# A change to a kernel

A Trainium2 kernel in Tile for eight cores. Each change is traced through the code before it is run; then its result is given, and at the end why.

## The inputs

From the reference program:

~~~python
D_MODEL = 2048
BATCH = 1
SEQ = 256
DEPTH = 1
N_MEM = 256
WIDTH_A = D_MODEL
WIDTH_B = D_MODEL
MIX_WIDTH = WIDTH_A + WIDTH_B
HEAD_DIM = 128
N_HEADS_B = WIDTH_B // HEAD_DIM
CONV_WIDTH_A = 3
CONV_WIDTH_B = 4
LRU_C = 8.0
XATTN_HEADS = 4
XATTN_HEAD_DIM = D_MODEL // XATTN_HEADS
IN_COLS = 4 * WIDTH_A + 2 * WIDTH_B
RMS_EPS = 1e-6
kernel_name = "hymba_shortconv_rglru_memxattn"
_drawn_inputs = setup_float32
def setup_float32(seed: int = 0) -> dict:
    key = jax.random.key(0)
    ks = jax.random.split(key, 24)
    f32 = jnp.float32
    nrm = lambda k, shape, scale: jax.random.normal(k, shape, f32) * scale
    a_base = jax.random.uniform(ks[10], (DEPTH, WIDTH_B), f32, 0.9, 0.999)
    return {
        "x": nrm(ks[0], (BATCH, SEQ, D_MODEL), 1.0),
        "mem": nrm(ks[1], (BATCH, N_MEM, D_MODEL), 1.0),
        "norm_mix_g": 1.0 + nrm(ks[2], (DEPTH, D_MODEL), 0.02),
        "w_in": nrm(ks[3], (DEPTH, D_MODEL, IN_COLS), D_MODEL ** -0.5),
        "conv_a_w": nrm(ks[4], (DEPTH, CONV_WIDTH_A, WIDTH_A), CONV_WIDTH_A ** -0.5),
        "conv_a_b": nrm(ks[5], (DEPTH, WIDTH_A), 0.01),
        "conv_b_w": nrm(ks[6], (DEPTH, CONV_WIDTH_B, WIDTH_B), CONV_WIDTH_B ** -0.5),
        "conv_b_b": nrm(ks[7], (DEPTH, WIDTH_B), 0.01),
        "w_rgate": nrm(ks[8], (DEPTH, N_HEADS_B, HEAD_DIM, HEAD_DIM), HEAD_DIM ** -0.5),
        "b_rgate": nrm(ks[9], (DEPTH, WIDTH_B), 0.01),
        "w_igate": nrm(ks[11], (DEPTH, N_HEADS_B, HEAD_DIM, HEAD_DIM), HEAD_DIM ** -0.5),
        "b_igate": nrm(ks[12], (DEPTH, WIDTH_B), 0.01),
        "lru_lambda": jnp.log(a_base) - jnp.log1p(-a_base),
        "w_out": nrm(ks[13], (DEPTH, MIX_WIDTH, D_MODEL), MIX_WIDTH ** -0.5),
        "norm_x_g": 1.0 + nrm(ks[14], (DEPTH, D_MODEL), 0.02),
        "norm_mem_g": 1.0 + nrm(ks[15], (DEPTH, D_MODEL), 0.02),
        "w_q": nrm(ks[16], (DEPTH, D_MODEL, D_MODEL), D_MODEL ** -0.5),
        "w_kv": nrm(ks[17], (DEPTH, D_MODEL, 2 * D_MODEL), D_MODEL ** -0.5),
        "w_o": nrm(ks[18], (DEPTH, D_MODEL, D_MODEL), D_MODEL ** -0.5),
        "norm_f_g": 1.0 + nrm(ks[19], (D_MODEL,), 0.02),
    }
def setup_float32(seed=0):
    import zlib
    import numpy as np
    out = dict(_drawn_inputs(seed))
    spreads = {}
    factors = {'norm_mix_g': 3.364,
     'conv_a_b': 43.589,
     'conv_b_b': 57.664,
     'b_rgate': 64.0,
     'b_igate': 64.0,
     'norm_x_g': 28.575,
     'norm_mem_g': 27.149,
     'norm_f_g': 8.526}
    for name, (base, spread) in spreads.items():
        noise = np.random.default_rng([zlib.crc32(name.encode()), seed]).standard_normal(out[name].shape)
        drawn = base * np.exp(spread * noise) if base else spread * noise
        out[name] = __import__('jax').numpy.asarray(drawn.astype(out[name].dtype))
    for name, factor in factors.items():
        out[name] = (out[name] * factor).astype(out[name].dtype)
    return out
def setup_inputs():
    return {k: jnp.asarray(v).astype(jnp.bfloat16) for k, v in setup_float32(0).items()}
~~~

## The kernel

This version passes the check below.

~~~python
import concourse.bass as bass
from concourse import mybir
from concourse.replica_groups import get_cc_xor_peer_info
BF = mybir.dt.bfloat16
F16 = mybir.dt.float16
F32 = mybir.dt.float32
ACT = mybir.ActivationFunctionType
ALU = mybir.AluOpType
AX = mybir.AxisListType
ET = mybir.EngineType
ALL = ("core_a", "core_b", "hbm")
RG = [list(range(8))]
YS = 1.0 / 64.0
EPS = 1e-6
def input_shard_spec():
    return {
        "mem": (None, ALL, None),
        "conv_a_w": (None, None, ALL),
        "conv_a_b": (None, ALL),
        "conv_b_w": (None, None, ALL),
        "conv_b_b": (None, ALL),
        "w_rgate": (None, ALL, None, None),
        "b_rgate": (None, ALL),
        "w_igate": (None, ALL, None, None),
        "b_igate": (None, ALL),
        "lru_lambda": (None, ALL),
        "norm_x_g": (None, ALL),
        "w_q": (None, None, ALL),
        "w_o": (None, None, ALL),
        "norm_f_g": (ALL,),
    }
def kernel(tc, ins, outs):
    nc = tc.nc
    out = outs[0]
    V, S, G, T = nc.vector, nc.scalar, nc.gpsimd, nc.tensor
    with tc.sbuf_pool(name="sb", bufs=1) as sb, tc.sbuf_pool(name="wp", bufs=7) as wp, tc.tile_pool(
        name="ps", bufs=8, space=bass.MemoryType.PSUM
    ) as pp:
        def st(shape, dt, name):
            return sb.tile(shape, dt, name=name)
        def bank(shape, dt, name):
            return pp.tile(shape, dt, name=name, tag="bank")
        xt = sb.tile([128, 2, 2048], BF, name="xt", tag="x8")
        xT = sb.tile([128, 16, 256], F16, name="xT", tag="xT")
        xo = st([128, 2, 256], BF, "xo")
        memr = st([32, 2048], BF, "memr")
        mnr = st([32, 2048], F16, "mnr")
        mTs = st([128, 16, 32], F16, "mTs")
        mT = st([128, 8, 16, 32], F16, "mT")
        mc = st([128, 16, 8, 32], F16, "mc")
        wi = [wp.tile([128, 16, 256], BF, name="wi%d" % g, tag="w8") for g in range(6)]
        wo4 = st([128, 4, 2048], BF, "wout")
        wk = wp.tile([128, 16, 256], BF, name="wk", tag="w8")
        wq = wp.tile([128, 16, 256], BF, name="wq", tag="w8")
        wv = wp.tile([128, 16, 256], BF, name="wv", tag="w8")
        wo = wp.tile([128, 16, 256], BF, name="wo", tag="w8")
        rg = st([128, 2, 128], BF, "rgw")
        ig = st([128, 2, 128], BF, "igw")
        grow = st([16, 128], BF, "grow")
        mgrow = st([16, 128], BF, "mgrow")
        prow = st([48, 128], BF, "prow")
        gpr = st([128, 16], F32, "gpr")
        prm = st([128, 48], F32, "prm")
        gfb = st([128, 256], BF, "gfb")
        idb = st([128, 128], BF, "idb")
        idbs = st([128, 128], BF, "idbs")
        idh = st([128, 128], F16, "idh")
        idf = st([128, 128], F32, "idf")
        onf = st([128, 128], F32, "onf")
        one = st([128, 1], F32, "one")
        eps1 = st([128, 1], F32, "eps1")
        eps2 = st([128, 1], F32, "eps2")
        warm = st([128, 512], BF, "warm")
        ra = [st([128, 8, 256], F16, "ra%d" % t) for t in range(2)]
        rh = [st([128, 8, 2, 128], F16, "rh%d" % t) for t in range(2)]
        rs = [st([128, 8, 1], F32, "rs%d" % t) for t in range(2)]
        rp = [st([128, 2, 128], F16, "rp%d" % t) for t in range(2)]
        rk = st([128, 2, 256], F16, "rk")
        ro0 = [st([128, 8, 128], F16, "ro0%d" % j) for j in range(2)]
        ro1 = st([128, 8, 2, 128], F16, "ro1")
        rf = [st([128, 8, 130], F32, "rf%d" % t) for t in range(2)]
        shared = [mT[:]] + [b[:] for b in ra + rh + rs + rp + ro0 + rf + [rk, ro1]]
        cc_cm = tc.collective(replica_groups=RG, shared_outs=shared, sems=15)
        cc = cc_cm.__enter__()
        ms_cm = tc.manual_schedule(engines={ET.PE, ET.Activation, ET.DVE, ET.Pool, ET.SP})
        ms_cm.__enter__()
        G.memset(warm[:], 0.0)
        V.memset(onf[:], 1.0)
        G.affine_select(out=idf[:], in_=onf[:], compare_op=ALU.is_equal, fill=0.0, base=0,
                        pattern=[[-1, 128]], channel_multiplier=1)
        V.memset(one[:], 1.0)
        oneb = st([128, 1], BF, "oneb")
        V.memset(oneb[:], 1.0)
        V.memset(eps1[:], EPS)
        tiny = st([128, 1], F32, "tiny")
        V.memset(tiny[:], 1e-30)
        V.memset(eps2[:], EPS * YS * YS)
        V.tensor_copy(idb[:], idf[:])
        V.tensor_copy(idh[:], idf[:])
        V.tensor_scalar(idbs[:], idf[:], YS, None, ALU.mult)
        xbp = st([128, 2, 260], F32, "xbp")
        V.memset(xbp[:, :, 0:4], 0.0)
        cvp = st([128, 2, 260], F32, "cvp")
        V.memset(cvp[:, :, 0:4], 0.0)
        x0 = ins["x"][0].rearrange("(t p) d -> p t d", p=128)
        def xload(eng, c):
            eng.dma_start(out=xt[:, :, c * 512 : c * 512 + 512], in_=x0[:, :, c * 512 : c * 512 + 512])
        xload(nc.sync, 0)
        nc.sync.dma_start(out=grow[:], in_=ins["norm_mix_g"].rearrange("a (j p) -> (a j) p", p=128))
        xload(nc.sync, 1)
        xload(nc.sync, 2)
        S.preload_act_table_set("natural_log_exp_and_others")
        pida = S.partition_id()
        for c in range(0, 12, 4):
            if c == 8:
                xload(S, 3)
            S.dma_start(
                out=wi[0][:, c : c + 4, :],
                in_=ins["w_in"][0, c * 128 : c * 128 + 512, bass.ds(pida * 256 + 2048 * 4, 256)].rearrange(
                    "(k p) c -> p k c", p=128))
        PR = {}
        row = 0
        for name, n in (
            ("lru_lambda", 2), ("conv_b_w", 8), ("conv_b_b", 2), ("b_rgate", 2), ("b_igate", 2),
            ("conv_a_w", 6), ("conv_a_b", 2), ("norm_x_g", 2),
        ):
            PR[name] = row
            G.dma_start(
                out=prow[row : row + n, :],
                in_=ins[name].rearrange("a k (j p) -> (a k j) p", p=128)
                if len(ins[name].shape) == 3
                else ins[name].rearrange("a (j p) -> (a j) p", p=128),
            )
            row += n
        NP = row
        pid = nc.sync.partition_id()
        GO = [4, 5, 3, 2, 0, 1]
        chain = []
        def thr(ins_, depth=3):
            if len(chain) >= depth:
                tc.add_manual_dep(ins_.ins, chain[-depth].ins.name,
                                  mybir.DependencyInfo(mybir.DependencyClass.Sync, mybir.DependencyReason.DATA),
                                  reason="load window")
            chain.append(ins_)
            return ins_
        def after(ins_, trig):
            tc.add_manual_dep(ins_.ins, trig.ins.name,
                              mybir.DependencyInfo(mybir.DependencyClass.Sync, mybir.DependencyReason.DATA),
                              reason="send first")
        def wload(dst, src, c, step):
            return thr(nc.sync.dma_start(
                out=dst[:, c : c + step, :],
                in_=src[c * 128 : (c + step) * 128, :].rearrange("(k p) c -> p k c", p=128),
            ))
        def win(g):
            return ins["w_in"][0, :, bass.ds(pid * 256 + 2048 * g, 256)]
        wload(wi[0], win(GO[0]), 12, 4)
        for c in range(0, 16, 4):
            wload(wi[1], win(GO[1]), c, 4)
            if c == 4:
                nc.sync.dma_start(out=memr[:], in_=ins["mem"][0])
        nc.sync.dma_start(out=mgrow[:], in_=ins["norm_mem_g"].rearrange("a (j p) -> (a j) p", p=128))
        nc.sync.dma_start(out=rg[:], in_=ins["w_rgate"][0].rearrange("h i j -> i h j"))
        nc.sync.dma_start(out=ig[:], in_=ins["w_igate"][0].rearrange("h i j -> i h j"))
        for i in range(2, 6):
            for c in range(0, 16, 8):
                wload(wi[i], win(GO[i]), c, 8)
        xr = ins["x"][0, :, bass.ds(pid * 256, 256)]
        nc.sync.dma_start(out=xo[:], in_=xr.rearrange("(t p) d -> p t d", p=128))
        for h in (1, 0):
            for k in range(2):
                thr(nc.sync.dma_start(
                    out=wo4[:, 2 * h + k, :],
                    in_=ins["w_out"][0, bass.ds(pid * 256 + 2048 * h + 128 * k, 128), :],
                ))
        for c in (0, 8):
            wload(wk, ins["w_kv"][0, :, bass.ds(pid * 256, 256)], c, 8)
        nc.sync.dma_start(out=gfb[:], in_=ins["norm_f_g"].rearrange("(o d) -> o d", o=1).to_broadcast([128, 256]))
        def col(name, k=0, j=0, n=1):
            r = PR[name] + 2 * k + j
            return prm[:, r : r + n]
        wb = bank([128, 512], F32, "warmb")
        for i in range(3):
            T.matmul(wb[:], warm[:, 0:128], warm[:], start=i == 0, stop=i == 2)
        b0 = bank([128, 256], F32, "pj0a")
        b1 = bank([128, 256], F32, "pj0b")
        sq8 = st([128, 2, 4], F32, "sq8")
        junk = st([128, 512], BF, "junk")
        def proj0(c):
            for k in range(4 * c, 4 * c + 4):
                T.matmul(b0[:], wi[0][:, k, 0:128], xT[:, k, :], start=k == 0, stop=k == 15)
                T.matmul(b1[:], wi[0][:, k, 128:256], xT[:, k, :], start=k == 0, stop=k == 15)
        pps = bank([128, 48], BF, "pps")
        ssq = st([128, 2], F32, "ssq")
        lam = prm[:, PR["lru_lambda"] : PR["lru_lambda"] + 2]
        sp = st([128, 8], F32, "sp")
        for c in range(4):
            tps = {}
            for k in range(4 * c, 4 * c + 4):
                tps[k] = bank([128, 256], BF, "tp")
                for t in range(2):
                    T.transpose(tps[k][:, t * 128 : t * 128 + 128], xt[:, t, k * 128 : k * 128 + 128], idb[:])
            if c == 0:
                gps = bank([128, 16], BF, "gps")
                T.transpose(gps[:], grow[:], idb[:16, :16])
                V.tensor_copy(gpr[:], gps[:])
            for t in range(2):
                S.activation(junk[:], xt[:, t, c * 512 : c * 512 + 512], ACT.Square, accum_out=sq8[:, t, c : c + 1])
            for k in range(4 * c, 4 * c + 4):
                V.tensor_scalar(xT[:, k, :], tps[k][:], gpr[:, k : k + 1], None, ALU.mult)
            if c:
                proj0(c - 1)
        V.tensor_reduce(ssq[:], sq8[:], AX.X, ALU.add)
        def rsqrt(dst, src, eps, n):
            tmp = st([n, dst.shape[1]], F32, "rt%d" % nc.next_id())
            S.activation(tmp[:], src, ACT.Ln, scale=1.0 / 2048.0, bias=eps[:n, :])
            S.activation(dst, tmp[:], ACT.Exp, scale=-0.5)
        rx = st([128, 2], F32, "rx")
        rsqrt(rx[:], ssq[:], eps1, 128)
        msq = st([32, 4], F32, "msq")
        for c in range(4):
            S.activation(junk[:32, :], memr[:, c * 512 : c * 512 + 512], ACT.Square, accum_out=msq[:, c : c + 1])
        proj0(3)
        rbp = bank([128, 256], F32, "rbp")
        dgs = []
        for t in range(2):
            dg = st([128, 128], F32, "dg%d" % t)
            V.tensor_scalar(dg[:], idf[:], rx[:, t : t + 1], None, ALU.mult)
            dgs.append(dg)
        def pmm(b, i, j, ks):
            for k in ks:
                T.matmul(b, wi[i][:, k, j * 128 : j * 128 + 128], xT[:, k, :], start=k == 0, stop=k == 15)
        for t in range(2):
            T.matmul(rbp[:, t * 128 : t * 128 + 128], onf[:], dgs[t][:], start=True, stop=True)
        T.transpose(pps[:, :NP], prow[:NP, :], idb[:NP, :NP])
        g0 = bank([128, 256], F32, "pj1a")
        g1 = bank([128, 256], F32, "pj1b")
        for c in range(0, 16, 4):
            pmm(g0[:], 1, 0, range(c, c + 4))
            pmm(g1[:], 1, 1, range(c, c + 4))
        rb = st([128, 1, 256], F32, "rb")
        V.tensor_copy(rb[:, 0, :], rbp[:])
        V.tensor_copy(prm[:, :NP], pps[:, :NP])
        rbB = rb[:].to_broadcast([128, 2, 256])
        V.tensor_tensor(xbp[:, 0, 4:260], b0[:], rb[:, 0, :], ALU.mult)
        V.tensor_tensor(xbp[:, 1, 4:260], b1[:], rb[:, 0, :], ALU.mult)
        def proj(i):
            b = bank([128, 2, 256], F32, "pj%d" % i)
            for j in range(2):
                pmm(b[:, j, :], i, j, range(16))
            return b
        def gather(dst, src, sem, pat):
            inc = cc.remote_dma_broadcast_einops(dst, src, remote_sem=cc.sems[sem], repeat=pat)
            trig = cc.last_trigger
            cc.wait_inc(cc.sems[sem], inc, acquire=[dst])
            return trig
        xc = st([128, 2, 256], F32, "xc")
        xch = st([128, 2, 256], F16, "xch")
        for j in range(2):
            S.activation(xc[:, j, :], xbp[:, j, 1:257], ACT.Identity, scale=col("conv_b_w", 0, j), bias=col("conv_b_b", 0, j))
        mss = st([32, 1], F32, "mss")
        V.tensor_reduce(mss[:], msq[:], AX.X, ALU.add)
        V.tensor_scalar(sp[:, 0:2], lam, -1.0, None, ALU.mult)
        V.tensor_tensor(sp[:, 2:4], sp[:, 0:2], lam, ALU.min)
        S.activation(sp[:, 4:6], sp[:, 2:4], ACT.Exp)
        S.activation(sp[:, 6:8], sp[:, 4:6], ACT.Ln, bias=one[:])
        mrs = st([32, 1], F32, "mrs")
        rsqrt(mrs[:], mss[:], eps1, 32)
        S.preload_act_table_set("exp_and_others")
        for k in range(1, 4):
            for j in range(2):
                V.scalar_tensor_tensor(xc[:, j, :], xbp[:, j, 1 + k : 257 + k], col("conv_b_w", k, j), xc[:, j, :], ALU.mult, ALU.add)
        for j in range(2):
            S.copy(xch[:, j, :], xc[:, j, :])
        gbn = st([128, 2, 256], F32, "gbn")
        V.tensor_tensor(gbn[:, 0, :], g0[:], rb[:, 0, :], ALU.mult)
        V.tensor_tensor(gbn[:, 1, :], g1[:], rb[:, 0, :], ALU.mult)
        V.tensor_scalar(sp[:, 0:2], sp[:, 0:2], 0.0, None, ALU.max)
        kc = st([128, 4], F32, "kc")
        spv = st([128, 2], F32, "spv")
        V.tensor_tensor(spv[:], sp[:, 0:2], sp[:, 6:8], ALU.add)
        V.tensor_scalar(kc[:, 0:2], spv[:], -4.0, None, ALU.mult)
        V.tensor_scalar(kc[:, 2:4], spv[:], 2.0, None, ALU.mult)
        hb = st([128, 4], F32, "hb")
        V.tensor_scalar(hb[:], col("b_rgate", 0, 0, 4), 0.5, None, ALU.mult)
        V.tensor_scalar(mnr[:], memr[:], mrs[:], None, ALU.mult)
        tr = st([128, 2, 256], F32, "tr")
        ti = st([128, 2, 256], F32, "ti")
        gp0 = bank([128, 256], F32, "pj2a")
        gp1 = bank([128, 256], F32, "pj2b")
        pmm(gp0[:], 2, 0, range(16))
        for w, o, hbc in ((rg, tr, 0), (ig, ti, 2)):
            gpb = bank([128, 2, 256], F32, "gate%d" % hbc)
            for j in range(2):
                T.matmul(gpb[:, j, :], w[:, j, :], xch[:, j, :], start=True, stop=True)
            for j in range(2):
                S.activation(o[:, j, :], gpb[:, j, :], ACT.Tanh, scale=0.5, bias=hb[:, hbc + j : hbc + j + 1])
        pmm(gp1[:], 2, 1, range(16))
        av = st([128, 2, 256], F32, "av")
        th = st([128, 2, 256], F32, "th")
        for j in range(2):
            S.activation(th[:, j, :], tr[:, j, :], ACT.Tanh, scale=kc[:, 2 + j : 3 + j], bias=kc[:, 2 + j : 3 + j])
        for j in range(2):
            S.activation(av[:, j, :], tr[:, j, :], ACT.Exp, scale=kc[:, j : j + 1], bias=kc[:, j : j + 1])
        tgb = st([128, 2, 256], F32, "tgb")
        S.activation(tgb[:], gbn[:], ACT.Tanh, scale=0.5)
        u = ti
        V.scalar_tensor_tensor(u[:], ti[:], 1.0, xc[:], ALU.add, ALU.mult)
        sg = tgb
        V.scalar_tensor_tensor(sg[:], tgb[:], 1.0, gbn[:], ALU.add, ALU.mult)
        rb2 = st([128, 1, 256], F32, "rb2")
        V.tensor_tensor(rb2[:], rb[:], rb[:], ALU.mult)
        rb2B = rb2[:].to_broadcast([128, 2, 256])
        gn = st([128, 2, 256], F32, "gn")
        V.tensor_tensor(gn[:, 0, :], gp0[:], rb[:, 0, :], ALU.mult)
        V.tensor_tensor(gn[:, 1, :], gp1[:], rb[:, 0, :], ALU.mult)
        tg = st([128, 2, 256], F32, "tg")
        S.activation(tg[:], gn[:], ACT.Tanh, scale=0.5)
        S.preload_act_table_set("natural_log_exp_and_others")
        S.activation(th[:], th[:], ACT.Ln, bias=tiny[:])
        S.activation(th[:], th[:], ACT.Exp, scale=0.5)
        V.scalar_tensor_tensor(gn[:], tg[:], 1.0, gn[:], ALU.add, ALU.mult)
        V.tensor_tensor(gn[:], gn[:], rbB, ALU.mult)
        cp = proj(3)
        mtp = bank([128, 16, 32], F16, "mtp")
        for k in range(16):
            T.transpose(mtp[:, k, :], mnr[:, k * 128 : k * 128 + 128], idh[:32, :32])
        gmp = bank([128, 16], BF, "gmp")
        T.transpose(gmp[:], mgrow[:], idb[:16, :16])
        gmr = st([128, 16], F32, "gmr")
        V.tensor_copy(gmr[:], gmp[:])
        gm = gmr[:].unsqueeze(2).to_broadcast([128, 16, 32])
        cs = st([128, 2, 256], F32, "cs")
        V.tensor_tensor(cs[:], cp[:], rb2B, ALU.mult)
        V.tensor_tensor(mTs[:], mtp[:], gm, ALU.mult)
        gather(mT[:], mTs[:], 0, "R p k i -> S p R k i")
        V.scalar_tensor_tensor(th[:], av[:], 1.0, th[:], ALU.add, ALU.mult)
        V.tensor_tensor(u[:, :, 1:256], u[:, :, 1:256], th[:, :, 1:256], ALU.mult)
        hh = tr
        for j in range(2):
            V.tensor_tensor_scan(hh[:, j, :], av[:, j, :], u[:, j, :], 0.0, ALU.mult, ALU.add)
        yb = st([128, 2, 256], F16, "yb")
        V.scalar_tensor_tensor(yb[:], hh[:], YS * 0.25, sg[:], ALU.mult, ALU.mult)
        vp = proj(4)
        V.tensor_tensor(cvp[:, :, 4:260], vp[:], cs[:], ALU.mult)
        bp = proj(5)
        ca = st([128, 2, 256], F32, "ca")
        for j in range(2):
            V.tensor_scalar(ca[:, j, :], cvp[:, j, 2:258], col("conv_a_w", 0, j), col("conv_a_b", 0, j), ALU.mult, ALU.add)
        for k in range(1, 3):
            for j in range(2):
                V.scalar_tensor_tensor(ca[:, j, :], cvp[:, j, 2 + k : 258 + k], col("conv_a_w", k, j), ca[:, j, :], ALU.mult, ALU.add)
        V.scalar_tensor_tensor(ca[:], ca[:], YS * 0.5, gn[:], ALU.mult, ALU.mult)
        ya = st([128, 2, 256], F16, "ya")
        for t in range(2):
            ts = slice(t * 128, t * 128 + 128)
            V.tensor_tensor(ya[:, :, ts], bp[:, :, ts], ca[:, :, ts], ALU.mult)
        mf = mc[:].rearrange("p k r i -> p k (r i)")
        pht = sb.tile([128, 2, 8, 256], F16, name="pht", tag="xT")
        def wout(t):
            ts = slice(t * 128, t * 128 + 128)
            cols = ((0, 512), (512, 1024), (1024, 1536), (1536, 1792), (1792, 2048))
            bs = [bank([128, b - a], F32, "wb%d_%d" % (t, n)) for n, (a, b) in enumerate(cols)]
            yk = ((yb, 0, 2), (yb, 1, 3), (ya, 0, 0), (ya, 1, 1))
            def mm(n, i):
                y, j, kk = yk[i]
                T.matmul(bs[n][:], y[:, j, ts], wo4[:, kk, cols[n][0] : cols[n][1]], start=i == 0, stop=i == 3)
            if t == 0:
                for i in range(2):
                    for n in range(5):
                        mm(n, i)
            pf = pht[:, t].rearrange("p a b -> p (a b)")
            for n in range(5):
                for i in range(2 if t == 0 else 0, 4):
                    mm(n, i)
                o = pf[:, cols[n][0] : cols[n][1]]
                ev = V.tensor_copy(o, bs[n][:]) if n in (1, 3) else S.copy(o, bs[n][:])
            inc = cc.remote_dma_broadcast_einops(
                ra[t][:], pht[:, t], remote_sem=cc.sems[1 + t], rearrange="R p S f -> S p R f")
            cc.wait_inc(cc.sems[1 + t], inc, acquire=[ra[t][:]])
            return ev
        hg = [st([128, 2, 128], F16, "hg%d" % t) for t in range(2)]
        hs = [st([128, 2, 128], F16, "hs%d" % t) for t in range(2)]
        hq = [st([128, 2, 128], BF, "hq%d" % t) for t in range(2)]
        ssl = [st([128, 1], F32, "ssl%d" % t) for t in range(2)]
        def hsum(t):
            bs = [bank([128, 128], F32, "hb%d_%d" % (t, dt)) for dt in range(2)]
            for dt in range(2):
                ds = slice(dt * 128, dt * 128 + 128)
                T.matmul(bs[dt][:], xo[:, t, ds], idbs[:], start=True, stop=False)
                for r in range(8):
                    T.matmul(bs[dt][:], ra[t][:, r, ds], idh[:], start=False, stop=r == 7)
                ev = V.tensor_scalar(hg[t][:, dt, :], bs[dt][:], col("norm_x_g", 0, dt), None, ALU.mult)
            gather(rh[t][:], hg[t][:], 3 + t, "R p k i -> S p R k i")
            for dt in range(2):
                S.activation(hq[t][:, dt, :], bs[dt][:], ACT.Square)
                S.copy(hs[t][:, dt, :], bs[dt][:])
            return ev
        def hss(t):
            sp_ = bank([128, 1], F32, "ss%d" % t)
            for dt in range(2):
                T.matmul(sp_[:], hq[t][:, dt, :], oneb[:], start=dt == 0, stop=dt == 1)
            V.tensor_copy(ssl[t][:], sp_[:])
            gather(rs[t][:], ssl[t][:], 5 + t, "R p i -> S p R i")
        K16 = st([128, 2, 256], F16, "K16")
        V16 = st([128, 2, 256], F16, "V16")
        def kproj(j):
            b = bank([128, 256], F32, "kp%d" % j)
            for k in range(16):
                T.matmul(b[:], wk[:, k, j * 128 : j * 128 + 128], mT[:, :, k, :], start=k == 0, stop=k == 15)
            S.copy(K16[:, j, :], b[:])
        vb = {}
        def vproj(m, ks=range(16)):
            if ks[0] == 0:
                vb[m] = bank([128, 256], F32, "vp%d" % m)
            for k in ks:
                T.matmul(vb[m][:], mf[:, k, m * 128 : m * 128 + 128], wv[:, k, :], start=k == 0, stop=k == 15)
            if ks[-1] == 15:
                S.copy(V16[:, m, :], vb[m][:])
        def vproj1(j):
            b = bank([128, 128], F32, "vq%d" % j)
            js = slice(j * 128, j * 128 + 128)
            for k in range(16):
                T.matmul(b[:], mf[:, k, 128:256], wv[:, k, js], start=k == 0, stop=k == 15)
            S.copy(V16[:, 1, js], b[:])
        q16 = [st([128, 2, 128], F16, "q%d" % t) for t in range(2)]
        sc = [st([128, 1], F32, "sc%d" % t) for t in range(2)]
        def qproj(t, j):
            b = bank([128, 128], F32, "qb%d%d" % (t, j))
            for k in range(16):
                T.matmul(b[:], wq[:, k, j * 128 : j * 128 + 128], rh[t][:, k // 2, k % 2, :], start=k == 0, stop=k == 15)
            return V.tensor_copy(q16[t][:, j, :], b[:])
        def to_peer(dst, src, sem):
            for arm in tc.SwitchCoreId([ET.Pool], n=128):
                peer = get_cc_xor_peer_info(arm.logical, 1)
                cc.remote_dma(dst, src, remote_sem=cc.sems[sem], pid=peer.peer_pid,
                              routing_id=peer.peer_routing_id, dma_engine_mask=peer.peer_dma_mask)
            cc.wait_inc(cc.sems[sem], 16, acquire=[dst])
        sbk = {}
        def score_own(t):
            s = sbk[t] = bank([128, 256], F32, "sb%d" % t)
            for j in range(2):
                T.matmul(s[:], q16[t][:, j, :], K16[:, j, :], start=j == 0, stop=False)
        def score_peer(t):
            s = sbk[t]
            for j in range(2):
                T.matmul(s[:], rp[t][:, j, :], rk[:, j, :], start=False, stop=j == 1)
        def scale(t):
            ss = st([128, 1], F32, "sst%d" % t)
            V.tensor_reduce(ss[:], rs[t][:].rearrange("p r o -> p (r o)"), AX.X, ALU.add)
            rsqrt(sc[t][:], ss[:], eps2, 128)
            V.tensor_scalar(sc[t][:], sc[t][:], 512 ** -0.5, None, ALU.mult)
        o16 = [st([128, 2, 128], F16, "o%d" % t) for t in range(2)]
        p16 = [st([128, 256], F16, "p16_%d" % t) for t in range(2)]
        sm = [st([128, 1], F32, "sm%d" % t) for t in range(2)]
        dr = [st([128, 128], F16, "dr%d" % t) for t in range(2)]
        def soft(t):
            mx = st([128, 1], F32, "mx%d" % t)
            V.reduce_max(mx[:], sbk[t][:], AX.X)
            nb = st([128, 1], F32, "nb%d" % t)
            V.scalar_tensor_tensor(nb[:], mx[:], -1.0, sc[t][:], ALU.mult, ALU.mult)
            S.activation(p16[t][:], sbk[t][:], ACT.Exp, scale=sc[t][:], bias=nb[:], accum_out=sm[t][:])
            V.reciprocal(sm[t][:], sm[t][:])
            V.tensor_scalar(dr[t][:], idh[:], sm[t][:], None, ALU.mult)
        pTs = [st([128, 2, 128], F16, "pTs%d" % t) for t in range(2)]
        def pt_(t):
            for m in range(2):
                b = bank([128, 128], F32, "pT%d%d" % (t, m))
                T.matmul(b[:], p16[t][:, m * 128 : m * 128 + 128], dr[t][:], start=True, stop=True)
                if m:
                    S.copy(pTs[t][:, m, :], b[:])
                else:
                    V.tensor_copy(pTs[t][:, m, :], b[:])
        def pv(t, j):
            ob = bank([128, 128], F32, "ob%d%d" % (t, j))
            for m in range(2):
                T.matmul(ob[:], V16[:, m, j * 128 : j * 128 + 128], pTs[t][:, m, :], start=m == 0, stop=m == 1)
            if j:
                S.activation(o16[t][:, j, :], ob[:], ACT.Copy, scale=YS)
            else:
                V.tensor_scalar(o16[t][:, j, :], ob[:], YS, None, ALU.mult)
            if t == 0:
                gather(ro0[j][:], o16[t][:, j, :], (9, 14)[j], "R p i -> S p R i")
            elif j:
                gather(ro1[:], o16[t][:], 10, "R p k i -> S p R k i")
        ots = sb.tile([128, 2, 8, 256], BF, name="ots", tag="x8")
        def oproj(t):
            bs = [bank([128, 128], F32, "of%d_%d" % (t, dt)) for dt in range(2)]
            for dt in range(2):
                T.matmul(bs[dt][:], hs[t][:, dt, :], idh[:], start=True, stop=False)
            if t == 0:
                wm = bank([128, 512], F32, "warm2")
                for i in range(4):
                    T.matmul(wm[:], warm[:, 0:128], warm[:], start=i == 0, stop=i == 3)
            if t == 0:
                for k in range(8):
                    for dt in range(2):
                        T.matmul(bs[dt][:], ro0[0][:, k, :], wo[:, 2 * k, dt * 128 : dt * 128 + 128], start=False, stop=False)
            for dt in range(2):
                ds = slice(dt * 128, dt * 128 + 128)
                if t == 0:
                    for k in range(8):
                        T.matmul(bs[dt][:], ro0[1][:, k, :], wo[:, 2 * k + 1, ds], start=False, stop=k == 7)
                else:
                    for k in range(16):
                        T.matmul(bs[dt][:], ro1[:, k // 2, k % 2, :], wo[:, k, ds], start=False, stop=k == 15)
                fj = st([128, 128], BF, "fj%d%d" % (t, dt))
                V.tensor_tensor(rf[t][:, 0, 2 + 64 * dt : 66 + 64 * dt].bitcast(F16), bs[dt][:], gfb[:, ds], ALU.mult)
                S.activation(fj[:], bs[dt][:], ACT.Square, accum_out=rf[t][:, 0, dt : dt + 1])
            n = sum(bin(get_cc_xor_peer_info(0, r).peer_dma_mask).count("1") for r in range(1, 8))
            for arm in tc.SwitchCoreId([ET.Pool], n=128):
                r = arm.logical % 8
                if r == 0:
                    cc.wait_inc(cc.sems[11 + t], n, acquire=[rf[t][:, 1:8, :]])
                else:
                    peer = get_cc_xor_peer_info(arm.logical, r)
                    cc.remote_dma(rf[t][:, r, :], rf[t][:, 0, :], remote_sem=cc.sems[11 + t], pid=peer.peer_pid,
                                  routing_id=peer.peer_routing_id, dma_engine_mask=peer.peer_dma_mask)
        def final(t):
            tot = st([128, 1], F32, "tot%d" % t)
            V.tensor_reduce(tot[:], rf[t][:, :, 0:2], AX.XY, ALU.add)
            rr = st([128, 1], F32, "rr%d" % t)
            rsqrt(rr[:], tot[:], eps2, 128)
            for a in (0, 4):
                V.tensor_scalar(ots[:, t, a : a + 3, :], rf[t][:, a : a + 3, 2:130].bitcast(F16), rr[:], None, ALU.mult)
                S.activation(ots[:, t, a + 3 : a + 4, :], rf[t][:, a + 3 : a + 4, 2:130].bitcast(F16), ACT.Copy, scale=rr[:])
                nc.sync.dma_start(
                    out=out[0, t * 128 : t * 128 + 128, a * 256 : a * 256 + 1024],
                    in_=ots[:, t, a : a + 4].rearrange("p r f -> p (r f)"))
        for c in (0,):
            wload(wq, ins["w_q"][0], c, 8)
        e_r0 = wout(0)
        after(wload(wq, ins["w_q"][0], 8, 8), e_r0)
        for k in range(0, 16, 4):
            V.tensor_copy(mc[:, k : k + 4, :, :], mT[:, :, k : k + 4, :].rearrange("p r k i -> p k r i"))
        wout(1)
        wvs = ins["w_kv"][0, :, bass.ds(pid * 256 + 2048, 256)]
        e_h0 = hsum(0)
        for t in range(2):
            V.memset(rf[t][:], 0.0)
        after(wload(wv, wvs, 0, 8), e_h0)
        kproj(0)
        e_h1 = hsum(1)
        after(wload(wv, wvs, 8, 8), e_h1)
        hss(0)
        kproj(1)
        to_peer(rk[:], K16[:], 13)
        hss(1)
        qproj(0, 0)
        e_q0 = qproj(0, 1)
        to_peer(rp[0][:], q16[0][:], 7)
        after(wload(wo, ins["w_o"][0], 0, 4), e_q0)
        scale(0)
        qproj(1, 0)
        e_q1 = qproj(1, 1)
        to_peer(rp[1][:], q16[1][:], 8)
        for c in range(4, 16, 4):
            after(wload(wo, ins["w_o"][0], c, 4), e_q1)
        scale(1)
        score_own(0)
        vproj(0, range(8))
        score_peer(0)
        soft(0)
        vproj(0, range(8, 16))
        score_own(1)
        score_peer(1)
        soft(1)
        vproj1(0)
        pt_(0)
        vproj1(1)
        pt_(1)
        pv(0, 0)
        pv(0, 1)
        pv(1, 0)
        pv(1, 1)
        oproj(0)
        oproj(1)
        final(0)
        final(1)
        ms_cm.__exit__(None, None, None)
        cc_cm.__exit__(None, None, None)
~~~

## The check

Each version is built for the chip and then run in the instruction-level simulator with its race detector on. The run must end, and the outputs must be finite and agree with the reference within bounds. A version can fail by a data race, a semaphore race, a deadlock, NaN or inf, wrong values, a read of memory that it has not written, or a refusal by the build. The simulator fills memory that was never written with NaN and refuses most reads of bytes that still belong to an earlier tile. Tile gives a tile its slot at its first write; tiles of one tag take their slots in the order in which the code first writes them, while other ready work may be reordered; a deadlock over slots is found when the kernel is built.

## Change 1, to the kernel above

~~~diff
--- before.py
+++ after.py
@@ -73,13 +73,13 @@
         warm = st([128, 512], BF, "warm")
         ra = [st([128, 8, 256], F16, "ra%d" % t) for t in range(2)]
         rh = [st([128, 8, 2, 128], F16, "rh%d" % t) for t in range(2)]
-        rs = [st([128, 8, 1], F32, "rs%d" % t) for t in range(2)]
+        rs = st([128, 8, 2], F32, "rs")
         rp = [st([128, 2, 128], F16, "rp%d" % t) for t in range(2)]
         rk = st([128, 2, 256], F16, "rk")
         ro0 = [st([128, 8, 128], F16, "ro0%d" % j) for j in range(2)]
-        ro1 = st([128, 8, 2, 128], F16, "ro1")
+        ro1 = [st([128, 8, 128], F16, "ro1%d" % j) for j in range(2)]
         rf = [st([128, 8, 130], F32, "rf%d" % t) for t in range(2)]
-        shared = [mT[:]] + [b[:] for b in ra + rh + rs + rp + ro0 + rf + [rk, ro1]]
+        shared = [mT[:]] + [b[:] for b in ra + rh + rp + ro0 + ro1 + rf + [rk, rs]]
         cc_cm = tc.collective(replica_groups=RG, shared_outs=shared, sems=15)
         cc = cc_cm.__enter__()
         ms_cm = tc.manual_schedule(engines={ET.PE, ET.Activation, ET.DVE, ET.Pool, ET.SP})
@@ -218,26 +218,30 @@
         rx = st([128, 2], F32, "rx")
         rsqrt(rx[:], ssq[:], eps1, 128)
         msq = st([32, 4], F32, "msq")
-        for c in range(4):
-            S.activation(junk[:32, :], memr[:, c * 512 : c * 512 + 512], ACT.Square, accum_out=msq[:, c : c + 1])
+        def memsq(cs):
+            for c in cs:
+                S.activation(junk[:32, :], memr[:, c * 512 : c * 512 + 512], ACT.Square, accum_out=msq[:, c : c + 1])
+        memsq((0, 1))
         proj0(3)
+        def pmm(b, i, j, ks):
+            for k in ks:
+                T.matmul(b, wi[i][:, k, j * 128 : j * 128 + 128], xT[:, k, :], start=k == 0, stop=k == 15)
+        g0 = bank([128, 256], F32, "pj1a")
+        g1 = bank([128, 256], F32, "pj1b")
         rbp = bank([128, 256], F32, "rbp")
         dgs = []
         for t in range(2):
             dg = st([128, 128], F32, "dg%d" % t)
             V.tensor_scalar(dg[:], idf[:], rx[:, t : t + 1], None, ALU.mult)
             dgs.append(dg)
-        def pmm(b, i, j, ks):
-            for k in ks:
-                T.matmul(b, wi[i][:, k, j * 128 : j * 128 + 128], xT[:, k, :], start=k == 0, stop=k == 15)
-        for t in range(2):
-            T.matmul(rbp[:, t * 128 : t * 128 + 128], onf[:], dgs[t][:], start=True, stop=True)
-        T.transpose(pps[:, :NP], prow[:NP, :], idb[:NP, :NP])
-        g0 = bank([128, 256], F32, "pj1a")
-        g1 = bank([128, 256], F32, "pj1b")
+        V.memset(rf[0][:], 0.0)
         for c in range(0, 16, 4):
             pmm(g0[:], 1, 0, range(c, c + 4))
             pmm(g1[:], 1, 1, range(c, c + 4))
+            if c == 0:
+                for t in range(2):
+                    T.matmul(rbp[:, t * 128 : t * 128 + 128], onf[:], dgs[t][:], start=True, stop=True)
+                T.transpose(pps[:, :NP], prow[:NP, :], idb[:NP, :NP])
         rb = st([128, 1, 256], F32, "rb")
         V.tensor_copy(rb[:, 0, :], rbp[:])
         V.tensor_copy(prm[:, :NP], pps[:, :NP])
@@ -258,14 +262,10 @@
         xch = st([128, 2, 256], F16, "xch")
         for j in range(2):
             S.activation(xc[:, j, :], xbp[:, j, 1:257], ACT.Identity, scale=col("conv_b_w", 0, j), bias=col("conv_b_b", 0, j))
-        mss = st([32, 1], F32, "mss")
-        V.tensor_reduce(mss[:], msq[:], AX.X, ALU.add)
         V.tensor_scalar(sp[:, 0:2], lam, -1.0, None, ALU.mult)
         V.tensor_tensor(sp[:, 2:4], sp[:, 0:2], lam, ALU.min)
         S.activation(sp[:, 4:6], sp[:, 2:4], ACT.Exp)
         S.activation(sp[:, 6:8], sp[:, 4:6], ACT.Ln, bias=one[:])
-        mrs = st([32, 1], F32, "mrs")
-        rsqrt(mrs[:], mss[:], eps1, 32)
         S.preload_act_table_set("exp_and_others")
         for k in range(1, 4):
             for j in range(2):
@@ -283,7 +283,7 @@
         V.tensor_scalar(kc[:, 2:4], spv[:], 2.0, None, ALU.mult)
         hb = st([128, 4], F32, "hb")
         V.tensor_scalar(hb[:], col("b_rgate", 0, 0, 4), 0.5, None, ALU.mult)
-        V.tensor_scalar(mnr[:], memr[:], mrs[:], None, ALU.mult)
+        V.memset(rf[1][:], 0.0)
         tr = st([128, 2, 256], F32, "tr")
         ti = st([128, 2, 256], F32, "ti")
         gp0 = bank([128, 256], F32, "pj2a")
@@ -304,14 +304,17 @@
             S.activation(av[:, j, :], tr[:, j, :], ACT.Exp, scale=kc[:, j : j + 1], bias=kc[:, j : j + 1])
         tgb = st([128, 2, 256], F32, "tgb")
         S.activation(tgb[:], gbn[:], ACT.Tanh, scale=0.5)
+        memsq((2, 3))
+        mss = st([32, 1], F32, "mss")
         u = ti
         V.scalar_tensor_tensor(u[:], ti[:], 1.0, xc[:], ALU.add, ALU.mult)
         sg = tgb
         V.scalar_tensor_tensor(sg[:], tgb[:], 1.0, gbn[:], ALU.add, ALU.mult)
         rb2 = st([128, 1, 256], F32, "rb2")
-        V.tensor_tensor(rb2[:], rb[:], rb[:], ALU.mult)
+        G.tensor_tensor(rb2[:], rb[:], rb[:], ALU.mult)
         rb2B = rb2[:].to_broadcast([128, 2, 256])
         gn = st([128, 2, 256], F32, "gn")
+        V.tensor_reduce(mss[:], msq[:], AX.X, ALU.add)
         V.tensor_tensor(gn[:, 0, :], gp0[:], rb[:, 0, :], ALU.mult)
         V.tensor_tensor(gn[:, 1, :], gp1[:], rb[:, 0, :], ALU.mult)
         tg = st([128, 2, 256], F32, "tg")
@@ -319,21 +322,15 @@
         S.preload_act_table_set("natural_log_exp_and_others")
         S.activation(th[:], th[:], ACT.Ln, bias=tiny[:])
         S.activation(th[:], th[:], ACT.Exp, scale=0.5)
+        mrs = st([32, 1], F32, "mrs")
+        rsqrt(mrs[:], mss[:], eps1, 32)
         V.scalar_tensor_tensor(gn[:], tg[:], 1.0, gn[:], ALU.add, ALU.mult)
-        V.tensor_tensor(gn[:], gn[:], rbB, ALU.mult)
+        G.tensor_tensor(gn[:], gn[:], rbB, ALU.mult)
         cp = proj(3)
-        mtp = bank([128, 16, 32], F16, "mtp")
-        for k in range(16):
-            T.transpose(mtp[:, k, :], mnr[:, k * 128 : k * 128 + 128], idh[:32, :32])
-        gmp = bank([128, 16], BF, "gmp")
-        T.transpose(gmp[:], mgrow[:], idb[:16, :16])
-        gmr = st([128, 16], F32, "gmr")
-        V.tensor_copy(gmr[:], gmp[:])
-        gm = gmr[:].unsqueeze(2).to_broadcast([128, 16, 32])
         cs = st([128, 2, 256], F32, "cs")
         V.tensor_tensor(cs[:], cp[:], rb2B, ALU.mult)
-        V.tensor_tensor(mTs[:], mtp[:], gm, ALU.mult)
-        gather(mT[:], mTs[:], 0, "R p k i -> S p R k i")
+        for c in (0, 1024):
+            S.activation(mnr[:, c : c + 1024], memr[:, c : c + 1024], ACT.Copy, scale=mrs[:])
         V.scalar_tensor_tensor(th[:], av[:], 1.0, th[:], ALU.add, ALU.mult)
         V.tensor_tensor(u[:, :, 1:256], u[:, :, 1:256], th[:, :, 1:256], ALU.mult)
         hh = tr
@@ -343,10 +340,22 @@
         V.scalar_tensor_tensor(yb[:], hh[:], YS * 0.25, sg[:], ALU.mult, ALU.mult)
         vp = proj(4)
         V.tensor_tensor(cvp[:, :, 4:260], vp[:], cs[:], ALU.mult)
-        bp = proj(5)
+        bp = bank([128, 2, 256], F32, "pj5")
+        pmm(bp[:, 0, :], 5, 0, range(16))
+        mtp = bank([128, 16, 32], F16, "mtp")
+        for k in range(16):
+            T.transpose(mtp[:, k, :], mnr[:, k * 128 : k * 128 + 128], idh[:32, :32])
+        gmp = bank([128, 16], BF, "gmp")
+        T.transpose(gmp[:], mgrow[:], idb[:16, :16])
+        pmm(bp[:, 1, :], 5, 1, range(16))
         ca = st([128, 2, 256], F32, "ca")
         for j in range(2):
-            V.tensor_scalar(ca[:, j, :], cvp[:, j, 2:258], col("conv_a_w", 0, j), col("conv_a_b", 0, j), ALU.mult, ALU.add)
+            S.activation(ca[:, j, :], cvp[:, j, 2:258], ACT.Identity, scale=col("conv_a_w", 0, j), bias=col("conv_a_b", 0, j))
+        gmr = st([128, 16], F32, "gmr")
+        V.tensor_copy(gmr[:], gmp[:])
+        gm = gmr[:].unsqueeze(2).to_broadcast([128, 16, 32])
+        V.tensor_tensor(mTs[:], mtp[:], gm, ALU.mult)
+        gather(mT[:], mTs[:], 0, "R p k i -> S p R k i")
         for k in range(1, 3):
             for j in range(2):
                 V.scalar_tensor_tensor(ca[:, j, :], cvp[:, j, 2 + k : 258 + k], col("conv_a_w", k, j), ca[:, j, :], ALU.mult, ALU.add)
@@ -380,28 +389,33 @@
             cc.wait_inc(cc.sems[1 + t], inc, acquire=[ra[t][:]])
             return ev
         hg = [st([128, 2, 128], F16, "hg%d" % t) for t in range(2)]
+        ra2 = [st([128, 2, 4, 128], F16, "ra2%d" % t) for t in range(2)]
         hs = [st([128, 2, 128], F16, "hs%d" % t) for t in range(2)]
         hq = [st([128, 2, 128], BF, "hq%d" % t) for t in range(2)]
-        ssl = [st([128, 1], F32, "ssl%d" % t) for t in range(2)]
+        ssl = st([128, 2], F32, "ssl")
         def hsum(t):
             bs = [bank([128, 128], F32, "hb%d_%d" % (t, dt)) for dt in range(2)]
             for dt in range(2):
                 ds = slice(dt * 128, dt * 128 + 128)
+                V.tensor_tensor(ra2[t][:, dt], ra[t][:, 0:4, ds], ra[t][:, 4:8, ds], ALU.add)
+            for dt in range(2):
+                ds = slice(dt * 128, dt * 128 + 128)
                 T.matmul(bs[dt][:], xo[:, t, ds], idbs[:], start=True, stop=False)
-                for r in range(8):
-                    T.matmul(bs[dt][:], ra[t][:, r, ds], idh[:], start=False, stop=r == 7)
+                for r in range(4):
+                    T.matmul(bs[dt][:], ra2[t][:, dt, r, :], idh[:], start=False, stop=r == 3)
                 ev = V.tensor_scalar(hg[t][:, dt, :], bs[dt][:], col("norm_x_g", 0, dt), None, ALU.mult)
             gather(rh[t][:], hg[t][:], 3 + t, "R p k i -> S p R k i")
             for dt in range(2):
                 S.activation(hq[t][:, dt, :], bs[dt][:], ACT.Square)
                 S.copy(hs[t][:, dt, :], bs[dt][:])
             return ev
-        def hss(t):
-            sp_ = bank([128, 1], F32, "ss%d" % t)
-            for dt in range(2):
-                T.matmul(sp_[:], hq[t][:, dt, :], oneb[:], start=dt == 0, stop=dt == 1)
-            V.tensor_copy(ssl[t][:], sp_[:])
-            gather(rs[t][:], ssl[t][:], 5 + t, "R p i -> S p R i")
+        def hss():
+            for t in range(2):
+                sp_ = bank([128, 1], F32, "ss%d" % t)
+                for dt in range(2):
+                    T.matmul(sp_[:], hq[t][:, dt, :], oneb[:], start=dt == 0, stop=dt == 1)
+                V.tensor_copy(ssl[:, t : t + 1], sp_[:])
+            gather(rs[:], ssl[:], 5, "R p i -> S p R i")
         K16 = st([128, 2, 256], F16, "K16")
         V16 = st([128, 2, 256], F16, "V16")
         def kproj(j):
@@ -417,12 +431,15 @@
                 T.matmul(vb[m][:], mf[:, k, m * 128 : m * 128 + 128], wv[:, k, :], start=k == 0, stop=k == 15)
             if ks[-1] == 15:
                 S.copy(V16[:, m, :], vb[m][:])
-        def vproj1(j):
-            b = bank([128, 128], F32, "vq%d" % j)
+        def vproj1(j, ks=range(16)):
+            if ks[0] == 0:
+                vb[2 + j] = bank([128, 128], F32, "vq%d" % j)
+            b = vb[2 + j]
             js = slice(j * 128, j * 128 + 128)
-            for k in range(16):
+            for k in ks:
                 T.matmul(b[:], mf[:, k, 128:256], wv[:, k, js], start=k == 0, stop=k == 15)
-            S.copy(V16[:, 1, js], b[:])
+            if ks[-1] == 15:
+                S.copy(V16[:, 1, js], b[:])
         q16 = [st([128, 2, 128], F16, "q%d" % t) for t in range(2)]
         sc = [st([128, 1], F32, "sc%d" % t) for t in range(2)]
         def qproj(t, j):
@@ -447,7 +464,7 @@
                 T.matmul(s[:], rp[t][:, j, :], rk[:, j, :], start=False, stop=j == 1)
         def scale(t):
             ss = st([128, 1], F32, "sst%d" % t)
-            V.tensor_reduce(ss[:], rs[t][:].rearrange("p r o -> p (r o)"), AX.X, ALU.add)
+            V.tensor_reduce(ss[:], rs[:, :, t : t + 1].rearrange("p r o -> p (r o)"), AX.X, ALU.add)
             rsqrt(sc[t][:], ss[:], eps2, 128)
             V.tensor_scalar(sc[t][:], sc[t][:], 512 ** -0.5, None, ALU.mult)
         o16 = [st([128, 2, 128], F16, "o%d" % t) for t in range(2)]
@@ -460,6 +477,7 @@
             nb = st([128, 1], F32, "nb%d" % t)
             V.scalar_tensor_tensor(nb[:], mx[:], -1.0, sc[t][:], ALU.mult, ALU.mult)
             S.activation(p16[t][:], sbk[t][:], ACT.Exp, scale=sc[t][:], bias=nb[:], accum_out=sm[t][:])
+        def soft2(t):
             V.reciprocal(sm[t][:], sm[t][:])
             V.tensor_scalar(dr[t][:], idh[:], sm[t][:], None, ALU.mult)
         pTs = [st([128, 2, 128], F16, "pTs%d" % t) for t in range(2)]
@@ -479,10 +497,7 @@
                 S.activation(o16[t][:, j, :], ob[:], ACT.Copy, scale=YS)
             else:
                 V.tensor_scalar(o16[t][:, j, :], ob[:], YS, None, ALU.mult)
-            if t == 0:
-                gather(ro0[j][:], o16[t][:, j, :], (9, 14)[j], "R p i -> S p R i")
-            elif j:
-                gather(ro1[:], o16[t][:], 10, "R p k i -> S p R k i")
+            gather((ro0, ro1)[t][j][:], o16[t][:, j, :], (9, 14, 10, 6)[2 * t + j], "R p i -> S p R i")
         ots = sb.tile([128, 2, 8, 256], BF, name="ots", tag="x8")
         def oproj(t):
             bs = [bank([128, 128], F32, "of%d_%d" % (t, dt)) for dt in range(2)]
@@ -490,20 +505,16 @@
                 T.matmul(bs[dt][:], hs[t][:, dt, :], idh[:], start=True, stop=False)
             if t == 0:
                 wm = bank([128, 512], F32, "warm2")
-                for i in range(4):
-                    T.matmul(wm[:], warm[:, 0:128], warm[:], start=i == 0, stop=i == 3)
-            if t == 0:
-                for k in range(8):
-                    for dt in range(2):
-                        T.matmul(bs[dt][:], ro0[0][:, k, :], wo[:, 2 * k, dt * 128 : dt * 128 + 128], start=False, stop=False)
+                for i in range(2):
+                    T.matmul(wm[:], warm[:, 0:128], warm[:], start=i == 0, stop=i == 1)
+            ro = (ro0, ro1)[t]
+            for k in range(8):
+                for dt in range(2):
+                    T.matmul(bs[dt][:], ro[0][:, k, :], wo[:, 2 * k, dt * 128 : dt * 128 + 128], start=False, stop=False)
             for dt in range(2):
                 ds = slice(dt * 128, dt * 128 + 128)
-                if t == 0:
-                    for k in range(8):
-                        T.matmul(bs[dt][:], ro0[1][:, k, :], wo[:, 2 * k + 1, ds], start=False, stop=k == 7)
-                else:
-                    for k in range(16):
-                        T.matmul(bs[dt][:], ro1[:, k // 2, k % 2, :], wo[:, k, ds], start=False, stop=k == 15)
+                for k in range(8):
+                    T.matmul(bs[dt][:], ro[1][:, k, :], wo[:, 2 * k + 1, ds], start=False, stop=k == 7)
                 fj = st([128, 128], BF, "fj%d%d" % (t, dt))
                 V.tensor_tensor(rf[t][:, 0, 2 + 64 * dt : 66 + 64 * dt].bitcast(F16), bs[dt][:], gfb[:, ds], ALU.mult)
                 S.activation(fj[:], bs[dt][:], ACT.Square, accum_out=rf[t][:, 0, dt : dt + 1])
@@ -522,7 +533,8 @@
             rr = st([128, 1], F32, "rr%d" % t)
             rsqrt(rr[:], tot[:], eps2, 128)
             for a in (0, 4):
-                V.tensor_scalar(ots[:, t, a : a + 3, :], rf[t][:, a : a + 3, 2:130].bitcast(F16), rr[:], None, ALU.mult)
+                V.tensor_scalar(ots[:, t, a : a + 2, :], rf[t][:, a : a + 2, 2:130].bitcast(F16), rr[:], None, ALU.mult)
+                V.tensor_scalar(ots[:, t, a + 2 : a + 3, :], rf[t][:, a + 2 : a + 3, 2:130].bitcast(F16), rr[:], None, ALU.mult)
                 S.activation(ots[:, t, a + 3 : a + 4, :], rf[t][:, a + 3 : a + 4, 2:130].bitcast(F16), ACT.Copy, scale=rr[:])
                 nc.sync.dma_start(
                     out=out[0, t * 128 : t * 128 + 128, a * 256 : a * 256 + 1024],
@@ -535,41 +547,41 @@
             V.tensor_copy(mc[:, k : k + 4, :, :], mT[:, :, k : k + 4, :].rearrange("p r k i -> p k r i"))
         wout(1)
         wvs = ins["w_kv"][0, :, bass.ds(pid * 256 + 2048, 256)]
+        kproj(0)
         e_h0 = hsum(0)
-        for t in range(2):
-            V.memset(rf[t][:], 0.0)
         after(wload(wv, wvs, 0, 8), e_h0)
-        kproj(0)
+        kproj(1)
         e_h1 = hsum(1)
         after(wload(wv, wvs, 8, 8), e_h1)
-        hss(0)
-        kproj(1)
         to_peer(rk[:], K16[:], 13)
-        hss(1)
         qproj(0, 0)
         e_q0 = qproj(0, 1)
+        hss()
         to_peer(rp[0][:], q16[0][:], 7)
         after(wload(wo, ins["w_o"][0], 0, 4), e_q0)
         scale(0)
+        scale(1)
+        vproj(0, range(8))
         qproj(1, 0)
         e_q1 = qproj(1, 1)
         to_peer(rp[1][:], q16[1][:], 8)
         for c in range(4, 16, 4):
             after(wload(wo, ins["w_o"][0], c, 4), e_q1)
-        scale(1)
         score_own(0)
-        vproj(0, range(8))
         score_peer(0)
         soft(0)
+        soft2(0)
         vproj(0, range(8, 16))
         score_own(1)
         score_peer(1)
         soft(1)
         vproj1(0)
         pt_(0)
-        vproj1(1)
+        soft2(1)
+        vproj1(1, range(12))
+        pv(0, 0)
+        vproj1(1, range(12, 16))
         pt_(1)
-        pv(0, 0)
         pv(0, 1)
         pv(1, 0)
         pv(1, 1)
~~~

### Trace

1. The hunks in order.
- `rs` becomes one [128, 8, 2] F32 tile; `ro1` becomes two [128, 8, 128] F16 tiles; `shared` follows.
- The memory squares are split, (0, 1) early and (2, 3) later. `g0`/`g1` are written before `rbp`/`pps`, whose matmuls sit after the first trip. `rf[0]` is cleared here.
- `mss`/`mrs` move later; the clear of `rf[1]` takes the place of the `mnr` write.
- `rb2` and the second `gn` product go to Pool; `mnr` is written by ScalarE.
- `bp` is split around the `mtp`/`gmp` transposes; `ca` starts on ScalarE; gather 0 moves later.
- `hsum` adds halves into the new `ra2`; `hss` serves both t, with `ssl` [128, 2], on sem 5.
- `vproj1` takes `ks`; `scale` reads a slice of `rs`; `soft2` is split off.
- `pv` gathers four times, on sems 9, 14, 10, 6; `oproj` takes the same form for both t.
- `final` splits one VectorE operation; the closing sequence is reordered.

2. Space. The additions are `ra2`, 2 × (2·4·128·2) = 4096 bytes, while `rs`, `ro1` and `ssl` stay about equal. The total needs adding, with 32-byte padding.
- `xt` through `mc`: 43008. The seven 8192 slots of `wp` give 100352; `wo4` gives 116736; gates, rows, constants and `warm` give 122272.
- `ra` 8192, `rh` 8192, `rs` 64, `rp` 1024, `rk` 1024, `ro0` 4096, `ro1` 4096, `rf` 8320: 157280.
- `xbp`, `cvp`, small tiles, `junk`, `dg`, `rb`: 164672. The mixing tiles, `xc` through `ya`, with the `rt` tiles: 191712.
- `hg`, `hs`, `hq` 3072, `ra2` 4096, `ssl` 32: 198912. The attention tiles, `fj`, `tot`, `rr`: about 207040.

The Trainium skill's SBUF page gives about 208 KiB usable, 212992 bytes. About 5.8 KiB remain, so it fits unless an unseen reservation is larger.

3. Semaphores. Gather 0 uses 0; `wout` 1, 2; `hsum` 3, 4; `hss` 5; `to_peer` 7, 8, 13; `pv` uses `(9, 14, 10, 6)[2 * t + j]`, so (0,0)→9, (0,1)→14, (1,0)→10, (1,1)→6; `oproj` 11, 12. Could sem 6 be met by an older increment? Its old user, `5 + t` at t=1, is gone. All fifteen numbers have one stream each.

4. PSUM slots before the projections end. After `proj0(3)` the held banks are `b0`, `b1`; then `g0`, `g1`, `rbp`, `pps` make six. `gp0` is the seventh and `gate0` the eighth. Does `gate2` wait for ever? `rbp` and `pps` are released by `V.tensor_copy(rb...)` and the `prm` copy, `b0`/`b1` by the `xbp` products, all ahead of `xch`, which `gate0` itself needs. The `rbp` matmuls at `c == 0` need `dgs`, written on VectorE from `rx`, which needs no later PE work. No cycle arises.

5. Squares and `mrs`. ScalarE runs `memsq((2, 3))` after `tgb`; VectorE reduces `msq[:]` after `sg`, and only then writes `gn`, which `tg` on ScalarE needs. ScalarE does the squares before `tg`, so neither blocks. All four columns of `msq` are written before the reduction. `rsqrt(mrs...)` follows the preload of `natural_log_exp_and_others`, so Ln and Exp are in the set. Is Square legal while `exp_and_others` is preloaded? The Trainium skill's ScalarE page says cheap functions are filler in every set, and that a back-end pass normally puts in a needed load. This leaves no clear fault. `mnr` is then written in two halves of 1024 with scale `mrs` [32, 1], covering all 2048 columns before the sixteen transposes.

6. Pool arithmetic. `G.tensor_tensor(rb2[:], rb[:], rb[:], ...)` and the `gn` product have SBUF F32 operands only, which meets the rule that Pool cannot touch PSUM. `rb` is written by VectorE; the two Pool products are independent of one another, so the hazard of cores running ahead does not arise. `cs` reads `rb2` and `ca` reads `gn`, both tracked by Tile. Could Pool sit behind a collective wait first? Gather 0, the first gather in the code, comes after both.

7. The split `bp`. `pmm(bp[:, 0, :], ...)` ends with stop at k=15. The transposes write `mtp` (1024 bytes) and `gmp`, each in its own bank. The later start in `bp[:, 1, :]` clears written-bits of the whole bank, but column half 0 is complete and its data stays. When `wout(0)` begins, `bp`, `mtp`, `gmp` plus five banks are at most eight, and VectorE frees `mtp`/`gmp` without later PE work.

ScalarE's `ca` reads `cvp` and `prm`; mult then add equals scale and bias. VectorE writes `mTs` before gather 0. `pht` reuses the slot of `xT`, whose last reader is `pmm(bp[:, 1, :], ...)`, before the first eviction.

8. `hsum`. `ra2[t][:, dt]` is [128, 4, 128]; the inputs `ra[t][:, 0:4, ds]` and `ra[t][:, 4:8, ds]` match, both starting at partition 0. At dt=0 ds is 0:128, at dt=1 128:256, so all of `ra2` is written before `ra2[t][:, dt, r, :]` is read for r=0..3. The sum covers ranks r and r+4, eight in all. `cc.wait_inc(..., acquire=[ra[t][:]])` names the bytes, so a VectorE reader is ordered by it. One extra fp16 rounding per pair is of the same order as the fp16 rounding already on each part. This is an elementwise add, not a running reduction.

9. `rf` clears. `rf[1]` is cleared before the gate work. Can a peer's write land earlier? A peer sends `rf` only after its `oproj(0)` read `ro0`, and this core contributes to `ro0[0]` from `o16[0][:, 0, :]`, written on VectorE after both clears. The order holds across cores, and nothing else writes rows 1 to 7 of `rf`, which the peers write, between.

10. `hss` and `scale`. `ssl[:, 0:1]` and `ssl[:, 1:2]` are both written before the gather; `rs[p, R, i]` gets both columns. `rs[:, :, t : t + 1].rearrange("p r o -> p (r o)")` merges a dimension of 8 with step 2 and a dimension of 1. As an access pattern it is expressible, [2, 8]; whether the rearrange accepts it rests on the builder, and no printed line shows a refusal. `hq` is complete for both t, since `hsum(1)` precedes `hss()`.

11. Pool and VectorE order at the end. If Pool blocks at its waits, its order is `rk`, `rs`, `rp[0]`, `rp[1]`. `rk` needs `K16` from both `kproj` calls, already issued. `rs` needs the `hss` matmuls after `qproj(0, 1)`, which need `rh[0]`, waited for earlier. VectorE blocks in `scale(0)` on `rs`; `rp[0]` needs `q16[0]`, copied before that; `rp[1]` needs the copies after `scale(1)`, which Pool does not hold back. SP issues `wv` halves after `e_h0`, `e_h1` and `wo` after `e_q0`, `e_q1`, each earlier on SP than any of their users' needs. No cycle forms.

12. Attention. `vb[3]` opens at `range(12)`, k=0..11, stays open through `pv(0, 0)` in another bank, and closes with k=12..15, when `V16[:, 1, 128:256]` is copied. `pv(0, 0)` reads columns 0:128 of both m, written by `vproj(0, range(8, 16))` and `vproj1(0)`. `pv(0, 1)` follows the last copy. Held banks stay far below eight. `soft2(0)` precedes `pt_(0)`, and `soft2(1)` precedes `pt_(1)`, so `dr` is always written.

13. `oproj`. For either t, k=0..7 use `wo[:, 2 * k]` with `ro[0]`, then `wo[:, 2 * k + 1]` with `ro[1]`, matching the old `k // 2, k % 2` indexing. The two dt groups lie in separate banks. `final` covers columns a, a+1, then a+2, then a+3.

14. Weighing. No certain fault appears. The riskiest new access is the early clear of `rf`, closed by the chain through `o16` and `gather((ro0, ro1)[t][j][:], ...)`; the merged slice of `rs` and the space left are residual build risks. The forecast is a pass.

Verdict before the run: it passes the check (chance of passing: 84 in 100).

### Result

The version passed the check.

## Why change 1 passed

A near version failed with a data race:

~~~text
concourse.bass_interp.WorkerRaceCondition: Worker process crashed during simulation: 1 (exit code 1)
Worker 1 raised bass_rust.RaceCondition: Multi-core race on rf0_151: prior op issued by core 0, current op issued by core 2 (detected on core 0)
WRITE(rf0_151) without proper synchronization with prior op WRITE(rf0_151) which is core 0 Pool instruction #16, but this WRITE is only synchronized with core 0 Pool instructions through #7.
Prior Instruction I-194 :  PL Memset wait:S[DMAHOSTGEN0_88]>=16 out=[dt.float32@rf0_151_set:[[1040, 128], [1, 1040]]] mode=Const constant=0  update:S[Pool_88]++1 layer=timed_kernel
[cut]
~~~

From that version to this one (the hunks that bear on the fault; 5 others are left out):

~~~diff
--- before.py
+++ after.py
@@ -133,6 +133,4 @@
             )
             row += n
-        for t in range(2):
-            G.memset(rf[t][:], 0.0)
         NP = row
         pid = nc.sync.partition_id()
@@ -237,4 +235,5 @@
             V.tensor_scalar(dg[:], idf[:], rx[:, t : t + 1], None, ALU.mult)
             dgs.append(dg)
+        V.memset(rf[0][:], 0.0)
         for c in range(0, 16, 4):
             pmm(g0[:], 1, 0, range(c, c + 4))
@@ -285,4 +284,5 @@
         hb = st([128, 4], F32, "hb")
         V.tensor_scalar(hb[:], col("b_rgate", 0, 0, 4), 0.5, None, ALU.mult)
+        V.memset(rf[1][:], 0.0)
         tr = st([128, 2, 256], F32, "tr")
         ti = st([128, 2, 256], F32, "ti")
~~~

The riskiest line is `V.memset(rf[0][:], 0.0)`: other cores later push rows into `rf[0]`, and no local wait stands between that clear and those writes. A remote write must trail the clear through a chain of semaphores across cores.

Here the chain exists. The clear of `rf[0]`, like that of `rf[1]`, sits on VectorE. Later VectorE writes `o16[t][:, 0, :]`, and the gather into `ro0[0]` sends those bytes. Its count is a later tick of that engine's strict-FIFO queue (queue order from a skill page), so a peer's `oproj(0)`, having acquired `ro0`, stands behind the clear before it sends `rf[0]`.

The near version ran `G.memset(rf[t][:], 0.0)` on Pool, right after the `prow` loads. The message names that Memset, core 0 Pool instruction #16, against core 2's write, which was "only synchronized with core 0 Pool instructions through #7". The pair is therefore known. Likely, nothing on core 0 that feeds a send to core 2 waited for a Pool compute tick as late as #16, and issuing later sends from Pool does not count as its completion.

The deciding rule, from the message: a remote write needs a synchronised path behind the last local write to the same bytes. The kernel before the change also cleared on VectorE, after `hsum(0)` and ahead of `o16`.

On a chip. No chip run of this version is shown, and a pass in the simulator leaves that open.

The trace in hindsight. The forecast was right. Step 9 decided it: the clears on VectorE precede `o16[t][:, 0, :]` on the same engine, and a peer sends `rf` only after reading `ro0`. The 207040 bytes of step 2 recount exactly, leaving about 5,800 of about 212,800, and all fifteen semaphore numbers of step 3 have one user each. The result settles the open doubts: the unseen reservation in step 2, the builder's acceptance of `rs[:, :, t : t + 1].rearrange("p r o -> p (r o)")` in step 10, and, in the simulator only, Square under the preloaded set in step 5. Step 11's Pool order was conditional; `cc.wait_inc` holds no engine by default, so that worry does not arise.

To carry over. When the clear of a buffer that peers write moves to another engine, check that a send which every writing peer waits for before its write is ordered behind the clear's completion, for example by sending what a later compute instruction of that same engine wrote.
